# A change to a kernel

A Trainium2 kernel in Tile for eight cores. Each change is traced through the code before it is run; then its result is given, and at the end why.

## The inputs

From the reference program:

~~~python
D_MODEL = 2048
BATCH = 1
SEQ = 256
DEPTH = 1
N_MIXERS = 2
EPS = 1e-6
ML_HEADS = 8
ML_DQK = 128
ML_DV = 256
ML_CHUNK = 64
GATE_CAP = 15.0
SW_HEADS = 32
SW_KV_HEADS = 4
SW_HEAD_DIM = 64
SW_WINDOW = 128
SW_BLOCK = 128
D_FF = 5632
CONV_WIDTH = 3
kernel_name = "hybrid_mlstm_swa_convffn_adaln"
_drawn_inputs = setup_float32
def setup_float32(seed: int = 0) -> dict:
    key = jax.random.key(0)
    ks = jax.random.split(key, 24)
    D, F = D_MODEL, D_FF
    H = ML_HEADS
    ml_in = 2 * H * ML_DQK + 2 * H * ML_DV + 2 * H
    sw_in = (SW_HEADS + 2 * SW_KV_HEADS) * SW_HEAD_DIM
    def nrm(k, shape, scale):
        return jax.random.normal(k, shape, jnp.float32) * scale
    f_bias = jnp.linspace(3.0, 6.0, H, dtype=jnp.float32)
    gate_bias = jnp.concatenate([nrm(ks[4], (H,), 0.1), f_bias + nrm(ks[5], (H,), 0.1)])
    return {
        "x": nrm(ks[0], (BATCH, SEQ, D), 1.0),
        "c": nrm(ks[1], (BATCH, D), 1.0),
        "l0_w_mod": nrm(ks[2], (D, 6 * D), 0.5 * D ** -0.5),
        "l0_b_mod": nrm(ks[3], (6 * D,), 0.01),
        "l0_w_in": nrm(ks[6], (D, ml_in), D ** -0.5),
        "l0_gate_bias": gate_bias,
        "l0_h_norm": 1.0 + nrm(ks[7], (H * ML_DV,), 0.02),
        "l0_w_out": nrm(ks[8], (H * ML_DV, D), (H * ML_DV) ** -0.5),
        "l0_w_up": nrm(ks[9], (D, 2 * F), D ** -0.5),
        "l0_conv_w": nrm(ks[10], (CONV_WIDTH, 2 * F), CONV_WIDTH ** -0.5),
        "l0_conv_b": nrm(ks[11], (2 * F,), 0.01),
        "l0_w_down": nrm(ks[12], (F, D), F ** -0.5),
        "l1_w_mod": nrm(ks[13], (D, 6 * D), 0.5 * D ** -0.5),
        "l1_b_mod": nrm(ks[14], (6 * D,), 0.01),
        "l1_w_qkv": nrm(ks[15], (D, sw_in), D ** -0.5),
        "l1_q_norm": 1.0 + nrm(ks[16], (SW_HEAD_DIM,), 0.02),
        "l1_k_norm": 1.0 + nrm(ks[17], (SW_HEAD_DIM,), 0.02),
        "l1_sinks": nrm(ks[18], (SW_HEADS,), 1.0),
        "l1_w_out": nrm(ks[19], (SW_HEADS * SW_HEAD_DIM, D), (SW_HEADS * SW_HEAD_DIM) ** -0.5),
        "l1_w_up": nrm(ks[20], (D, 2 * F), D ** -0.5),
        "l1_conv_w": nrm(ks[21], (CONV_WIDTH, 2 * F), CONV_WIDTH ** -0.5),
        "l1_conv_b": nrm(ks[22], (2 * F,), 0.01),
        "l1_w_down": nrm(ks[23], (F, D), F ** -0.5),
    }
def setup_float32(seed=0):
    import zlib
    import numpy as np
    out = dict(_drawn_inputs(seed))
    spreads = {}
    factors = {'l0_b_mod': 4.938, 'l0_h_norm': 78.974, 'l0_conv_b': 87.613}
    for name, (base, spread) in spreads.items():
        noise = np.random.default_rng([zlib.crc32(name.encode()), seed]).standard_normal(out[name].shape)
        drawn = base * np.exp(spread * noise) if base else spread * noise
        out[name] = __import__('jax').numpy.asarray(drawn.astype(out[name].dtype))
    for name, factor in factors.items():
        out[name] = (out[name] * factor).astype(out[name].dtype)
    return out
def setup_inputs():
    return {k: jnp.asarray(v).astype(jnp.bfloat16) for k, v in setup_float32(0).items()}
~~~

## The kernel

This version passes the check below.

~~~python
import concourse.bass as bass
import concourse.tile as tile
from concourse import mybir
from concourse.libnrt import PhysicalAddress, get_dma_mask_from_physical, logical_to_physical_core_id
from concourse.masks import make_identity
BF = mybir.dt.bfloat16
F32 = mybir.dt.float32
ACT = mybir.ActivationFunctionType
ALU = mybir.AluOpType
D = 2048
S = 256
NH = 8
DK = 128
DV = 256
FF = 5632
FC = FF // 8
KT = D // 128
EPS = 1e-6
CAP = 15.0
GROUPS = [list(range(8))]
def input_shard_spec():
    return {}
def kernel(tc, ins, outs):
    nc = tc.nc
    with nc.allow_non_contiguous_dma(reason="per-core column slices"), nc.allow_low_precision(
        reason="bf16 operands"
    ):
        _body(tc, nc, ins, outs[0])
def _body(tc, nc, ins, out):
    x_d = ins["x"]
    w_mod = ins["l0_w_mod"]
    w_in = ins["l0_w_in"]
    w_out = ins["l0_w_out"]
    w_up = ins["l0_w_up"]
    w_down = ins["l0_w_down"]
    pe, act, dve, pool, sp = nc.tensor, nc.scalar, nc.vector, nc.gpsimd, nc.sync
    ET = mybir.EngineType
    with (
        tc.sbuf_pool(name="per", bufs=1) as per,
        tc.sbuf_pool(name="wk", bufs=2) as wk,
        tc.sbuf_pool(name="wmp", bufs=3) as wmp,
        tc.psum_pool(name="pm", bufs=5) as pm,
        tc.psum_pool(name="pt", bufs=3) as pt,
        tc.manual_schedule(engines={ET.PE, ET.Activation, ET.DVE, ET.Pool, ET.SP}),
    ):
        def P(shape, dt, name):
            return per.tile(shape, dt, name=name)
        ev0 = P([128, 8, 20], F32, "ev0")
        ev1 = [P([128, 8, 2, 128], BF, f"ev1_{h}") for h in range(2)]
        U = 129
        NU = 2 * U + 2
        ev2 = P([128, 2, 8, NU], BF, "ev2")
        PIECES = [(0, 0, 256), (1, 0, 128), (1, 128, 128)]
        ev3 = [P([128, 8, n], BF, f"ev3_{i}") for i, (_, _, n) in enumerate(PIECES)]
        ev4 = [P([128, 8, 256], BF, f"ev4_{t}") for t in range(2)]
        qkx = P([128, 3, S], BF, "qkx")
        shared = [ev0, qkx, *ev1, ev2, *ev3, *ev4]
        history = []
        last = [4]
        held = []
        def load(dst, src, depth=4):
            depth = last[0] = max(depth, last[0] - 1)
            i = sp.dma_start(out=dst, in_=src)
            while held:
                tc.add_manual_dep(i.ins, held.pop(), mybir.DependencyInfo(
                    mybir.DependencyClass.Sync, mybir.DependencyReason.DATA), reason="let an exchange go first")
            if len(history) >= depth:
                tc.add_manual_dep(i.ins, history[-depth], mybir.DependencyInfo(
                    mybir.DependencyClass.Sync, mybir.DependencyReason.DATA), reason="bounded load queue")
            history.append(i.ins.name)
        c16 = P([16, 128], BF, "c16")
        act.dma_start(out=c16[:], in_=ins["c"][0, :].rearrange("(k p) -> k p", p=128))
        xr = per.tile([128, 2, D], BF, name="xr", tag="big8")
        def load_x(t):
            for h in range(2):
                load(xr[:, t, h * 1024:(h + 1) * 1024], x_d[0, t * 128:(t + 1) * 128, h * 1024:(h + 1) * 1024])
        load_x(0)
        load_x(1)
        pid = nc.partition_id(engines=[ET.SP, ET.Pool, ET.DVE])
        act.preload_act_table_set("natural_log_exp_and_others")
        wmod_v = w_mod.rearrange("(k p) (s n) -> p k s n", p=128, s=6)
        def load_mod_part(w, seg, k, end, step):
            while k < end:
                n = KT - k if KT - k == 4 else step
                load(w[:, k:k + n, :], wmod_v[:, k:k + n, seg, bass.ds(pid * 256, 256)])
                k += n
        def load_mod(seg, step=4, end=KT):
            w = wmp.tile([128, KT, 256], BF, name=f"wm{seg}", tag="wm")
            load_mod_part(w, seg, 0, end, step)
            return w
        wsc1 = load_mod(1)
        wsh1 = load_mod(0)
        idb = P([128, 128], BF, "idb")
        make_identity(nc, idb[:])
        st = P([14, 128], BF, "st")
        pool.dma_start(out=st[0:12, :], in_=ins["l0_b_mod"].rearrange("(s n) -> s n", s=6)[:, bass.ds(pid * 256, 256)]
                       .rearrange("s (j p) -> s j p", p=128))
        pool.dma_start(out=st[12:14, :], in_=ins["l0_h_norm"][bass.ds(pid * 256, 256)].rearrange("(j p) -> j p", p=128))
        gb = P([128, 2], BF, "gb")
        pool.dma_start(out=gb[:], in_=ins["l0_gate_bias"].rearrange("(a h) -> a h", h=8)[:, bass.ds(pid, 1)]
                       .rearrange("a h -> (a h)").partition_broadcast(128))
        win_v = w_in.rearrange("(k p) n -> p k n", p=128)
        mine0 = P([128, 20], F32, "mine0")
        pool.dma_start(out=mine0[:, 4:20].bitcast(BF).rearrange("p (k n) -> p k n", k=2),
                       in_=win_v[:, bass.ds(pid * 2, 2), 6144:6160])
        xs = P([128, 2, 256], BF, "xs")
        for t in range(2):
            pool.tensor_copy(xs[:, t, :], xr[:, t, bass.ds(pid * 256, 256)])
        epst = P([128, 1], F32, "epst")
        dve.memset(epst[:], EPS)
        idf = P([128, 128], F32, "idf")
        make_identity(nc, idf[:])
        maskT = P([128, 128], BF, "maskT")
        dve.memset(maskT[:], 0.0)
        pool.affine_select(out=maskT[:], in_=maskT[:], compare_op=ALU.is_ge, fill=-30000.0,
                           base=0, pattern=[[1, 128]], channel_multiplier=-1)
        tri = P([128, 128], BF, "tri")
        dve.memset(tri[:], 1.0)
        pool.affine_select(out=tri[:], in_=tri[:], compare_op=ALU.is_ge, fill=0.0,
                           base=0, pattern=[[1, 128]], channel_multiplier=-1)
        zer = P([128, 512], BF, "zer")
        dve.memset(zer[:], 0.0)
        win = per.tile([128, KT * 784], BF, name="win", tag="win")
        wqk = win[:, KT * 16:KT * 272].rearrange("p (k n) -> p k n", k=KT)
        wv = win[:, KT * 272:KT * 528].rearrange("p (k n) -> p k n", k=KT)
        wo = win[:, KT * 528:KT * 784].rearrange("p (k n) -> p k n", k=KT)
        qk0 = (pid // 2) * 256 + (pid % 2) * 1024
        def load_qk(k0, k1):
            for k in range(k0, k1, 2):
                load(wqk[:, k:k + 2, :], win_v[:, k:k + 2, bass.ds(qk0, 256)], 7)
        load_qk(0, 10)
        wout = P([128, KT, 256], BF, "wout")
        wu = P([128, 2, KT, 512], BF, "wu")
        wuc = P([128, 2, KT, 256], BF, "wuc")
        wup_v = w_up.rearrange("(k p) (a n) -> p k a n", p=128, a=2)
        def load_up(c, a, chunks):
            for k, n in chunks:
                dst = wu[:, a, k:k + n, c * 256:(c + 1) * 256] if c < 2 else wuc[:, a, k:k + n, :]
                load(dst, wup_v[:, k:k + n, a, bass.ds(pid * FC + min(c * 256, FC - 256), 256)])
        wd = per.tile([128, 6, D], BF, name="wd", tag="win")
        def load_rest():
            for c in range(3):
                for a in range(2):
                    if c or a:
                        load_up(c, a, [(k, 4) for k in range(0, KT, 4)])
            for k in range(6):
                lo = 64 if k == 5 else 0
                for h in range(1 if lo else 2):
                    w = D if lo else D // 2
                    load(wd[lo:128, k, h * w:(h + 1) * w],
                         w_down[bass.ds(pid * FC + k * 128, 128 - lo), h * w:(h + 1) * w])
            return load_mod(5)
        v1 = P([128, 2, 256], BF, "v1")
        aT = P([128, 6, S], BF, "aT")
        onesb = P([128, 1], BF, "onesb")
        onesbb = P([128, 128], BF, "onesbb")
        negf = P([1, 128], BF, "negf")
        with tc.collective(replica_groups=GROUPS, shared_outs=[b[:] for b in shared], sems=14) as cc:
            sems = list(cc.sems)
            def exchange(dst, src, pattern, rearrange=False):
                sem = sems.pop(0)
                kw = dict(rearrange=pattern) if rearrange else dict(repeat=pattern)
                cc.remote_dma_broadcast_einops(dst, src, remote_sem=sem, **kw)
                cc.wait_inc(sem, 16, acquire=[dst])
            def point_to_point(target, dst, src, engines):
                sem = sems.pop(0)
                for arm in tc.SwitchCoreId([ET.Pool], n=512):
                    rank = arm.logical % 8
                    to = logical_to_physical_core_id(arm.logical - rank + target(rank), arm.node_id_4, trn_type="TRN2")
                    mask, n = 0, 0
                    for e in range(16):
                        if n < engines and get_dma_mask_from_physical(arm.pa.phys, to) >> e & 1:
                            mask, n = mask | 1 << e, n + 1
                    assert n == engines
                    pa = PhysicalAddress.from_phys(to, node_id=arm.node_id_4)
                    cc.remote_dma(dst(rank), src(rank), remote_sem=sem, pid=pa.pnc, routing_id=pa.rid, dma_engine_mask=mask)
                return sem
            pc = pt.tile([128, 16], BF, name="pc", tag="t")
            pe.transpose(pc[:], c16[:], idb[0:16, 0:16])
            ce = wk.tile([128, 16], F32, name="ce")
            act.activation(ce[:], pc[:], ACT.Exp, scale=-1.0)
            dve.tensor_scalar(ce[:], ce[:], 1.0, None, ALU.add)
            dve.reciprocal(ce[:], ce[:])
            sc = P([128, 16], BF, "sc")
            scf = P([128, 16], F32, "scf")
            dve.tensor_tensor(scf[:], ce[:], pc[:], ALU.mult)
            dve.tensor_copy(sc[:], scf[:])
            dve.memset(onesb[:], 1.0)
            dve.memset(onesbb[:], 1.0)
            dve.memset(negf[:], -1.0)
            dve.memset(aT[0:64, 5, :], 0.0)
            xnT = P([128, KT, S], BF, "xnT")
            def warm(n):
                pw = pt.tile([128, 512], F32, name="pw", tag="t")
                for _ in range(n):
                    pe.matmul(pw[:], idb[:], zer[:], start=True, stop=True)
            def gemv_start(w):
                ps = [pt.tile([128, 1], F32, name="pg", tag="t") for _ in range(2)]
                for g in range(4):
                    gemv_part(ps, w, g)
                return ps
            def gemv_part(ps, w, g):
                for j in range(2):
                    for k in range(4 * g, 4 * g + 4):
                        pe.matmul(ps[j][:], w[:, k, j * 128:(j + 1) * 128], sc[:, k:k + 1], start=k == 0, stop=k == KT - 1)
            def gemv_end(ps, dst, seg):
                for j in range(2):
                    b = cols[:, seg * 2 + j:seg * 2 + j + 1]
                    if j:
                        act.activation(dst[:, j:j + 1], ps[j][:], ACT.Identity, bias=b)
                    else:
                        i = dve.tensor_scalar(dst[:, j:j + 1], ps[j][:], b, None, ALU.add)
                return i.ins.name
            def gemv(w, dst, seg):
                ps = pt.tile([128, 2], F32, name="pg", tag="t")
                for j in range(2):
                    for k in range(KT):
                        pe.matmul(ps[:, j:j + 1], w[:, k, j * 128:(j + 1) * 128], sc[:, k:k + 1], start=k == 0, stop=k == KT - 1)
                dve.tensor_tensor(dst, ps[:], cols[:, seg * 2:seg * 2 + 2], ALU.add)
            def squares(t):
                ss = wk.tile([128, 2], F32, name="ss")
                for h in range(2):
                    junk = xnT[:, 12:16, :].rearrange("p k t -> p (k t)")
                    act.activation(junk, xr[:, t, h * 1024:(h + 1) * 1024], ACT.Square, accum_out=ss[:, h:h + 1])
                return ss
            def root(ss):
                s1 = wk.tile([128, 1], F32, name="s1")
                dve.tensor_tensor(s1[:], ss[:, 0:1], ss[:, 1:2], ALU.add)
                act.activation(s1[:], s1[:], ACT.Ln, scale=1.0 / D, bias=epst[:])
                act.activation(s1[:], s1[:], ACT.Exp, scale=-0.5)
                return s1
            def normalise(t, h, s1):
                dve.tensor_scalar(xr[:, t, h * 512:(h + 1) * 512], xr[:, t, h * 512:(h + 1) * 512], s1[:], None, ALU.mult)
            def trans(t, k):
                px = pt.tile([128, 4, 128], BF, name="px", tag="t")
                for i in range(4):
                    pe.transpose(px[:, i, :], xr[:, t, (k + i) * 128:(k + i + 1) * 128], idb[:])
                return px
            def evac_x(t, g, px, eng=dve):
                dst = xnT[:, 4 * g:4 * g + 4, t * 128:(t + 1) * 128]
                if eng is act:
                    act.activation(dst, px[:], ACT.Copy)
                else:
                    dve.tensor_copy(dst, px[:])
            cols = P([128, 14], F32, "cols")
            pst = pt.tile([128, 14], BF, name="pst", tag="t")
            warm(6)
            pe.transpose(pst[:], st[:], idb[0:14, 0:14])
            s1 = root(squares(0))
            dve.tensor_copy(cols[:], pst[:])
            dve.tensor_scalar(cols[:, 2:4], cols[:, 2:4], 1.0, None, ALU.add)
            dve.tensor_scalar(cols[:, 8:10], cols[:, 8:10], 1.0, None, ALU.add)
            ss1 = squares(1)
            for g in range(4):
                normalise(0, g, s1)
            pxs0 = []
            for g in range(4):
                pxs0.append(trans(0, 4 * g))
                if g == 2:
                    s1 = root(ss1)
                if g > 0:
                    evac_x(0, g - 1, pxs0[g - 1])
            for g in range(4):
                normalise(1, g, s1)
                if g == 0:
                    evac_x(0, 3, pxs0[3])
            pg0 = gemv_start(wsc1)
            pg1 = [pm.tile([128, 1], F32, name="pg", tag="m") for _ in range(2)]
            for g in range(3):
                evac_x(1, g, trans(1, 4 * g), act if g == 1 else dve)
                if g == 0:
                    gemv_end(pg0, mine0[:, 2:4], 1)
                gemv_part(pg1, wsh1, g)
            gemv_part(pg1, wsh1, 3)
            last_mod = gemv_end(pg1, mine0[:, 0:2], 0)
            evac_x(1, 3, trans(1, 12))
            warm(3)
            exchange(ev0[:], mine0[:], "R p f -> S p R f")
            held.append(last_mod)
            load_qk(10, KT)
            for k in range(0, KT, 4):
                load(wv[:, k:k + 4, :], win_v[:, k:k + 4, bass.ds(2048 + pid * 256, 256)])
            for k in range(0, KT, 4):
                load(wo[:, k:k + 4, :], win_v[:, k:k + 4, bass.ds(4096 + pid * 256, 256)])
            wout_v = w_out.rearrange("(k p) n -> p k n", p=128)
            for k, n in ((0, 3), (3, 3), (6, 3), (9, 3), (12, 4)):
                load(wout[:, k:k + n, :], wout_v[:, k:k + n, bass.ds(pid * 256, 256)], 5)
            wmg1 = load_mod(2)
            wsc2 = load_mod(4, 3, 12)
            ccol = P([44, 128], BF, "ccol")
            pool.memset(ccol[:], 0.0)
            for j in range(4):
                src = (ins["l0_conv_w"][j] if j < 3 else ins["l0_conv_b"]).rearrange("(a f) -> a f", a=2)
                r0 = j * 11
                pool.dma_start(out=ccol[r0:r0 + 10, :], in_=src[:, bass.ds(pid * FC, 640)].rearrange("a (t p) -> a t p", p=128))
                pool.dma_start(out=ccol[r0 + 10:r0 + 11, :], in_=src[:, bass.ds(pid * FC + 640, 64)])
            hmT = xnT
            def modulate(eng, dst, src, k):
                r, j = k // 2, k % 2
                if eng is act:
                    act.activation(dst, src, ACT.Identity, scale=ev0[:, r, 2 + j:3 + j], bias=ev0[:, r, j:j + 1])
                else:
                    eng.tensor_scalar(dst, src, ev0[:, r, 2 + j:3 + j], ev0[:, r, j:j + 1], ALU.mult, ALU.add)
            pgt = [pt.tile([128, 16], F32, name=f"pgt{t}", tag="t") for t in range(2)]
            pq = [pm.tile([128, S], F32, name=f"pq{a}", tag="m") for a in range(2)]
            for k in range(KT):
                modulate(act if k % 3 == 2 else dve, hmT[:, k, :], xnT[:, k, :], k)
                for t in range(2):
                    pe.matmul(pgt[t][:], hmT[:, k, t * 128:(t + 1) * 128], ev0[:, k // 2, 4 + k % 2 * 8:12 + k % 2 * 8].bitcast(BF), start=k == 0, stop=k == KT - 1)
                for a in range(2):
                    pe.matmul(pq[a][:], wqk[:, k, a * 128:(a + 1) * 128], hmT[:, k, :], start=k == 0, stop=k == KT - 1)
            gq = P([128, 2, 2], F32, "gq")
            for t in range(2):
                dve.tensor_tensor(gq[:, t, :], pgt[t][:].rearrange("p (a h) -> p a h", a=2)[:, :, bass.ds(pid, 1)]
                                  .rearrange("p a h -> p (a h)"), gb[:], ALU.add)
            act.activation(qkx[:, 0, :], pq[0][:], ACT.Copy, scale=DK ** -0.25)
            dve.tensor_scalar(qkx[:, 2, :], pq[1][:], DK ** -0.25, None, ALU.mult)
            swap = point_to_point(lambda rank: rank ^ 1, lambda rank: qkx[:, 1, :], lambda rank: qkx[:, 2 - 2 * (rank & 1), :], 16)
            cc.wait_inc(swap, 16, acquire=[qkx[:, 1, :]])
            pv = [pm.tile([128, 256], F32, name=f"pv{t}", tag="m") for t in range(2)]
            def v_proj(u0, u1):
                for k in range(2 * u0, 2 * u1):
                    for t in range(2):
                        pe.matmul(pv[t][:], hmT[:, k, t * 128:(t + 1) * 128], wv[:, k, :], start=k == 0, stop=k == KT - 1)
            v_proj(0, 4)
            gf = gq[:].rearrange("p t c -> p (t c)")
            ge = P([128, 4], F32, "ge")
            act.activation(ge[:], gf, ACT.Exp, scale=-2.0 / CAP)
            dve.tensor_scalar(ge[:], ge[:], 1.0, None, ALU.add)
            dve.reciprocal(ge[:], ge[:])
            gc = P([128, 2, 2], F32, "gc")
            dve.tensor_scalar(gc[:].rearrange("p t c -> p (t c)"), ge[:], 2 * CAP, -CAP, ALU.mult, ALU.add)
            ef = P([128, 2], F32, "ef")
            act.activation(ef[:], gc[:, :, 1], ACT.Exp, scale=-1.0)
            nlf = P([128, 2], F32, "nlf")
            act.activation(nlf[:], ef[:], ACT.Ln, bias=1.0)
            pcs = pt.tile([128, 2], F32, name="pcs", tag="t")
            nlp = P([128, 2, 2], BF, "nlp")
            dve.tensor_copy(nlp[:, 0, :], nlf[:])
            dve.tensor_tensor(nlp[:, 1, :], nlf[:], nlp[:, 0, :], ALU.subtract)
            for i in range(2):
                pe.matmul(pcs[:], tri[:], nlp[:, i, :], start=i == 0, stop=False)
            for i in range(2):
                pe.matmul(pcs[:, 1:2], onesbb[:], nlp[:, i, 0:1], start=False, stop=i == 1)
            acol = P([128, 2], F32, "acol")
            dve.tensor_tensor(acol[:], pcs[:], gc[:, :, 0], ALU.add)
            nF = P([128, 2], F32, "nF")
            dve.tensor_copy(nF[:], pcs[:])
            v_proj(4, 6)
            qT = P([128, S], BF, "qT")
            kT = P([128, S], BF, "kT")
            dve.tensor_copy(qT[:], qkx[:, bass.ds(pid % 2, 1), :].rearrange("p a t -> p (a t)"))
            dve.tensor_copy(kT[:], qkx[:, bass.ds(pid % 2 + 1, 1), :].rearrange("p a t -> p (a t)"))
            psc = pm.tile([128, 3, 128], F32, name="psc", tag="m")
            TS = ((0, 0), (1, 0), (1, 1))
            par = pt.tile([1, 256], F32, name="par", tag="t")
            for t in range(2):
                pe.transpose(par[:, t * 128:(t + 1) * 128], acol[:, t:t + 1], idf[:])
            mrow = P([1, 256], BF, "mrow")
            dve.tensor_tensor_scan(out=mrow[:], data0=zer[0:1, 0:256], data1=par[:], initial=0.0, op0=ALU.max, op1=ALU.max)
            v_proj(6, 7)
            for i, (t, s) in enumerate(TS):
                pe.matmul(psc[:, i, :], kT[:, s * 128:(s + 1) * 128], qT[:, t * 128:(t + 1) * 128], start=True, stop=True)
            v_proj(7, 8)
            for t in range(2):
                act.activation(v1[:, t, :], pv[t][:], ACT.Copy)
            dms = {}
            for t, s in TS:
                pdm = pt.tile([128, 128], F32, name="pdm", tag="t")
                if s == t:
                    pe.matmul(pdm[:], idb[:], maskT[:], start=True, stop=False)
                pe.matmul(pdm[:], negf[:], mrow[:, t * 128:(t + 1) * 128], start=s != t, stop=True)
                dm = P([128, 128], F32, f"dm{t}{s}")
                act.activation(dm[:], pdm[:], ACT.Exp, bias=acol[:, s:s + 1])
                dms[t, s] = dm
            po = [pm.tile([128, 2, 128], F32, name="po", tag="m")]
            def o_proj(t, u0, u1):
                for u in range(u0, u1):
                    j, k = u // KT, u % KT
                    pe.matmul(po[t][:, j, :], wo[:, k, j * 128:(j + 1) * 128], hmT[:, k, t * 128:(t + 1) * 128],
                              start=k == 0, stop=k == KT - 1)
            o_proj(0, 0, 8)
            pcl = pt.tile([128, 2, 2], BF, name="pcl", tag="t")
            for t in range(2):
                pe.transpose(pcl[:, t, 0:1], mrow[:, t * 128:(t + 1) * 128], idb[0:1, 0:1])
            ptl = {}
            for i, (t, s) in enumerate(TS):
                w = P([128, 128], BF, f"ptl{t}{s}")
                dve.tensor_tensor(w[:], dms[t, s][:], psc[:, i, :], ALU.mult)
                ptl[t, s] = w
            em = P([128, 2], F32, "em")
            dve.tensor_tensor(em[:], nF[:], pcl[:, :, 0], ALU.subtract)
            act.activation(em[:], em[:], ACT.Exp)
            o_proj(0, 8, 16)
            pn = [pm.tile([128, 256], F32, name=f"pn{t}", tag="m") for t in range(2)]
            pden = pt.tile([128, 2], F32, name="pden", tag="t")
            ssq = P([128, 2], F32, "ssq")
            for t in range(2):
                for s in range(t + 1):
                    pe.matmul(pden[:, t:t + 1], ptl[t, s][:], onesb[:], start=s == 0, stop=s == t)
            for t in range(2):
                for s in range(t + 1):
                    pe.matmul(pn[t][:], ptl[t, s][:], v1[:, s, :], start=s == 0, stop=s == t)
            o_proj(0, 16, 32)
            rd = P([128, 2], F32, "rd")
            dve.scalar_tensor_tensor(rd[:], pden[:], -1.0, em[:], ALU.mult, ALU.max)
            dve.tensor_tensor(rd[:], rd[:], pden[:], ALU.max)
            dve.scalar_tensor_tensor(rd[:], rd[:], EPS, rd[:], ALU.mult, ALU.mult)
            msq = P([128, 2], F32, "msq")
            def head_norm(t):
                jk = wk.tile([128, 256], BF, name="jk")
                act.activation(jk[:], pn[t][:], ACT.Square, accum_out=ssq[:, t:t + 1])
                act.activation(msq[:, t:t + 1], ssq[:, t:t + 1], ACT.Ln, scale=1.0 / DV, bias=rd[:, t:t + 1])
                act.activation(msq[:, t:t + 1], msq[:, t:t + 1], ACT.Exp, scale=-0.5)
                og = wk.tile([128, 256], BF, name="og")
                dve.tensor_scalar(og[:], pn[t][:], msq[:, t:t + 1], None, ALU.mult)
                return og
            last_turn = []
            def turn(og):
                pog = pt.tile([128, 2, 128], BF, name="pog", tag="t")
                for j in range(2):
                    pe.transpose(pog[:, j, :], og[:, j * 128:(j + 1) * 128], idb[:])
                w = wk.tile([128, 2, 128], BF, name="ogT")
                for j in range(2):
                    i = dve.tensor_scalar(w[:, j, :], pog[:, j, :], cols[:, 12 + j:13 + j], None, ALU.mult)
                last_turn.append(i.ins.name)
                return w
            def gate(t):
                eo = wk.tile([128, 2, 128], F32, name="eo")
                act.activation(eo[:], po[t][:], ACT.Exp, scale=-1.0)
                act.activation(eo[:], eo[:], ACT.Ln, bias=1.0)
                sg = wk.tile([128, 2, 128], BF, name="sgo")
                act.activation(sg[:], eo[:], ACT.Exp, scale=-1.0)
                return sg
            def send_o(t, ogT, sg):
                o1 = P([128, 2, 128], BF, f"o1_{t}")
                i = dve.tensor_tensor(o1[:], ogT[:], sg[:], ALU.mult)
                exchange(ev1[t][:], o1[:], "R p j f -> S p R j f")
                return i.ins.name
            xsT = P([128, 2, S], BF, "xsT")
            pxs = pt.tile([128, 2, S], BF, name="pxs", tag="t")
            for j in range(2):
                for t in range(2):
                    pe.transpose(pxs[:, j, t * 128:(t + 1) * 128], xs[:, t, j * 128:(j + 1) * 128], idb[:])
            po.append(pm.tile([128, 2, 128], F32, name="po", tag="m"))
            og0 = head_norm(0)
            sg0 = gate(0)
            o_proj(1, 0, 6)
            ogT0 = turn(og0)
            send_o(0, ogT0, sg0)
            held.append(last_turn[0])
            load_mod_part(wsc2, 4, 12, KT, 4)
            dve.tensor_copy(xsT[:], pxs[:])
            og1 = head_norm(1)
            g1 = P([128, 2], F32, "g1")
            sc2 = P([128, 2], F32, "sc2")
            o_proj(1, 6, 32)
            gemv(wmg1, g1[:], 2)
            ogT1 = turn(og1)
            sg1 = gate(1)
            held.append(send_o(1, ogT1, sg1))
            wsh2 = load_mod(3, 3)
            load_up(0, 0, [(0, 3), (3, 3)])
            ccols = P([128, 44], F32, "ccols")
            pcc = pt.tile([128, 44], BF, name="pcc", tag="t")
            pe.transpose(pcc[:], ccol[:], idb[0:44, 0:44])
            dve.tensor_copy(ccols[:], pcc[:])
            wsum = P([128, 11], F32, "wsum")
            dve.tensor_tensor(wsum[:], ccols[:, 0:11], ccols[:, 11:22], ALU.add)
            dve.tensor_tensor(wsum[:], wsum[:], ccols[:, 22:33], ALU.add)
            warm(1)
            def cw(tap, ft):
                return ccols[:, tap * 11 + ft:tap * 11 + ft + 1]
            x1T = [P([128, 2, 128], F32, f"x1T{t}") for t in range(2)]
            hf = [P([128, NU], BF, f"hf{t}") for t in range(2)]
            dve.memset(hf[0][:, 0:2 * U].rearrange("p (j n) -> p j n", j=2)[:, :, 128], 0.0)
            x1 = [P([128, 256], F32, f"x1_{t}") for t in range(2)]
            py = []
            def w_out_proj(t, j, k0=0, k1=KT):
                if j == 0 and k0 == 0:
                    py.append([pm.tile([128, 128], F32, name="py", tag="m") for _ in range(2)])
                for k in range(k0, k1):
                    pe.matmul(py[t][j][:], wout[:, k, j * 128:(j + 1) * 128], ev1[t][:, k // 2, k % 2, :],
                              start=k == 0, stop=k == KT - 1)
            def residual_sum(t):
                sq = wk.tile([128, 2, 128], BF, name="sq")
                prs = pt.tile([128, 1], F32, name="prs", tag="t")
                for j in range(2):
                    dve.scalar_tensor_tensor(x1T[t][:, j, :], py[t][j][:], g1[:, j:j + 1],
                                             xsT[:, j, t * 128:(t + 1) * 128], ALU.mult, ALU.add)
                    act.activation(sq[:, j, :], x1T[t][:, j, :], ACT.Square)
                sqs[t] = (sq, prs)
            sqs = {}
            def scale_hf(t):
                dve.tensor_scalar(hf[t][:, 0:128], x1T[t][:, 0, :], sc2[:, 0:1], None, ALU.mult)
                act.activation(hf[t][:, U:U + 128], x1T[t][:, 1, :], ACT.Copy, scale=sc2[:, 1:2])
            def send_hf(t):
                sq, prs = sqs[t]
                for j in range(2):
                    pe.matmul(prs[:], sq[:, j, :], onesb[:], start=j == 0, stop=j == 1)
                dve.tensor_copy(hf[t][:, 2 * U:2 * U + 1], prs[:])
                held.append(dve.tensor_tensor(hf[t][:, 2 * U + 1:2 * U + 2], prs[:], hf[t][:, 2 * U:2 * U + 1], ALU.subtract).ins.name)
                exchange(ev2[:, t], hf[t][:], "R p f -> S p R f")
            def residual(t):
                pxx = pt.tile([128, 256], F32, name="pxx", tag="t")
                for j in range(2):
                    pe.transpose(pxx[:, j * 128:(j + 1) * 128], x1T[t][:, j, :], idf[:])
                act.activation(x1[t][:], pxx[:], ACT.Copy)
            rb = P([128, S], F32, "rb")
            def rstd():
                tot = wk.tile([128, 2], F32, name="tot")
                dve.reduce_sum(tot[:], ev2[:, :, :, 2 * U:2 * U + 2], axis=mybir.AxisListType.XY)
                act.activation(tot[:], tot[:], ACT.Ln, scale=1.0 / D, bias=epst[:])
                act.activation(tot[:], tot[:], ACT.Exp, scale=-0.5)
                dg = wk.tile([128, 2, S], BF, name="dg", bufs=1)
                for t in range(2):
                    c = slice(t * 128, (t + 1) * 128)
                    dve.tensor_scalar(dg[:, 0, c], idf[:], tot[:, t:t + 1], None, ALU.mult)
                    dve.scalar_tensor_tensor(dg[:, 1, c], idf[:], tot[:, t:t + 1], dg[:, 0, c], ALU.mult, ALU.subtract)
                return dg
            def spread(dg):
                prb = pt.tile([128, S], F32, name="prb", tag="t")
                for i in range(2):
                    pe.matmul(prb[:], onesbb[:], dg[:, i, :], start=i == 0, stop=i == 1)
                act.activation(rb[:], prb[:], ACT.Copy)
            w_out_proj(0, 0)
            w_out_proj(0, 1)
            residual_sum(0)
            gemv(wsc2, sc2[:], 4)
            scale_hf(0)
            w_out_proj(1, 0, 0, 14)
            send_hf(0)
            load_up(0, 0, [(6, 3)])
            w_out_proj(1, 0, 14)
            w_out_proj(1, 1)
            residual_sum(1)
            gemv(wsh2, hf[1][:, 0:258].rearrange("p (j n) -> p j n", j=2)[:, :, 128], 3)
            scale_hf(1)
            send_hf(1)
            load_up(0, 0, [(9, 3), (12, 4)])
            wmg2 = load_rest()
            residual(0)
            residual(1)
            wux = P([128, KT, 2, 64], BF, "wux")
            zz = [P([128, 2 + S], BF, f"zz{ft}") for ft in range(11)]
            bs = P([128, 11], F32, "bs")
            pus = {}
            gates = {}
            acs = {}
            pool.memset(wd[0:64, 5, :], 0.0)
            def weights(ft, k):
                if ft == 10:
                    return wux[:, k].rearrange("p a n -> p (a n)")
                a, i = ft // 5, ft % 5
                return wu[:, a, k, i * 128:(i + 1) * 128] if i < 4 else wuc[:, a, k, 64:192]
            def mm_up(ft, k):
                pe.matmul(pus[ft][:], weights(ft, k), ev2[:, :, k // 2, (k % 2) * U:(k % 2) * U + U],
                          start=k == 0, stop=k == KT - 1)
            def mm_up_half(ft, t, k):
                pe.matmul(halves[ft][t][:], weights(ft, k), ev2[:, t, k // 2, (k % 2) * U:(k % 2) * U + U],
                          start=k == 0, stop=k == KT - 1)
            def new_up(ft, pool=pm):
                pus[ft] = pool.tile([128, 2, U], F32, name="pu", tag="m" if pool is pm else "t")
            halves = {}
            def evac(ft):
                z = zz[ft]
                if ft in halves:
                    for t in range(2):
                        dve.tensor_tensor(z[:, 2 + t * 128:130 + t * 128], halves[ft][t][:, 0:128],
                                          rb[:, t * 128:(t + 1) * 128], ALU.mult)
                    sh = halves[ft][1][:, 128:129]
                else:
                    dve.tensor_tensor(z[:, 2:258].rearrange("p (t n) -> p t n", t=2), pus[ft][:, :, 0:128],
                                      rb[:].rearrange("p (t n) -> p t n", t=2), ALU.mult)
                    sh = pus[ft][:, 1, 128:129]
                ac = wk.tile([128, S], F32, name="ac", bufs=4)
                acs[ft] = ac
                act.activation(bs[:, ft:ft + 1], sh, ACT.Identity, scale=wsum[:, ft:ft + 1], bias=cw(3, ft))
                act.activation(z[:, 0:2], sh.to_broadcast([128, 2]), ACT.Copy, scale=-1.0)
                act.activation(ac[:], z[:, 2:258], ACT.Identity, scale=cw(2, ft), bias=bs[:, ft:ft + 1])
            def tap(ft, i):
                z, ac = zz[ft], acs[ft]
                dve.scalar_tensor_tensor(ac[:], z[:, i:i + S], cw(i, ft), ac[:], ALU.mult, ALU.add)
            def gate_of(ft):
                r = slice(64, 128) if ft == 10 else slice(0, 128)
                sg = P([128, S], BF, f"sg{ft}")
                act.activation(sg[r, :], acs[ft][0:r.stop - r.start, :], ACT.Silu)
                gates[ft] = sg
            def product(ft):
                ac = acs[ft]
                if ft < 10:
                    dve.tensor_tensor(aT[:, ft - 5, :], gates[ft - 5][:], ac[:], ALU.mult)
                else:
                    dve.tensor_tensor(aT[64:128, 5, :], gates[10][64:128, :], ac[64:128, :], ALU.mult)
            convs = []
            products = []
            def finish_conv(between=lambda: None):
                ft = convs.pop(0) if convs else None
                if ft is not None:
                    tap(ft, 1)
                between()
                if ft is not None:
                    tap(ft, 0)
                    if ft < 5 or ft == 10:
                        gate_of(ft)
                while products:
                    product(products.pop(0))
                if ft is not None and ft >= 5:
                    products.append(ft)
            g2 = P([128, 2], F32, "g2")
            g2p = P([128, 2, 2], BF, "g2p")
            g2b = P([128, 256], F32, "g2b")
            def g2_gemv():
                gemv(wmg2, g2[:], 5)
                dve.tensor_copy(g2p[:, 0, :], g2[:])
                dve.tensor_tensor(g2p[:, 1, :], g2[:], g2p[:, 0, :], ALU.subtract)
            def g2_spread():
                pgb = pt.tile([128, 256], F32, name="pgb", tag="t")
                for j in range(2):
                    for i in range(2):
                        pe.matmul(pgb[:, j * 128:(j + 1) * 128], g2p[:, i, j:j + 1].to_broadcast([128, 128]), idb[:],
                                  start=i == 0, stop=i == 1)
                dve.tensor_copy(g2b[:], pgb[:])
            def extra(eng, a, k0, k1):
                for k in range(k0, k1, 4):
                    eng.tensor_copy(wux[:, k:k + 4, a], wuc[:, a, k:k + 4, 192:256])
            for ft in (0, 1):
                halves[ft] = [pm.tile([128, U], F32, name="pu", tag="m") for _ in range(2)]
            for t, k0, k1 in ((0, 0, 9), (1, 0, 9), (0, 9, 12), (1, 9, 12), (0, 12, 16), (1, 12, 16)):
                if (t, k0) == (0, 9):
                    dg = rstd()
                    act.preload_act_table_set("silu_and_others")
                for k in range(k0, k1):
                    for ft in (0, 1):
                        mm_up_half(ft, t, k)
            for ft in (5, 6):
                new_up(ft, pt)
            for k in range(KT):
                for ft in (5, 6):
                    mm_up(ft, k)
                if k == 1:
                    spread(dg)
            for ft in (0, 1):
                evac(ft)
                convs.append(ft)
            finish_conv()
            finish_conv()
            for ft in (5, 6):
                evac(ft)
                convs.append(ft)
            finish_conv()
            for ft in (2, 3, 7, 8, 4, 9, 10):
                if ft == 4:
                    extra(pool, 0, 0, 16)
                if ft == 9:
                    extra(dve, 1, 0, 16)
                new_up(ft)
                for k in range(KT):
                    mm_up(ft, k)
                finish_conv(lambda: evac(ft))
                convs.append(ft)
            while convs or products:
                finish_conv()
            part_ = per.tile([128, 2 * D], BF, name="part", tag="big8")
            part, o = [], 0
            for _, _, n in PIECES:
                part.append(part_[:, o:o + 8 * n].rearrange("p (s c) -> p s c", s=8))
                o += 8 * n
            KD = [0, 1, 2, 3, 4, 5]
            def down_bank(t, b, ks, pd):
                for k in ks:
                    rhs = wd[:, k, :].rearrange("p (s c) -> p s c", s=8)[:, :, b * 64:(b + 1) * 64]
                    pe.matmul(pd[:].rearrange("p (s c) -> p s c", s=8), aT[:, k, t * 128:(t + 1) * 128], rhs,
                              start=k == KD[0], stop=k == KD[-1])
            def down_out(t, b, pd, eng):
                i = 0 if t == 0 else 1 + b // 2
                dst = part[i][:, :, b * 64 - PIECES[i][1]:b * 64 - PIECES[i][1] + 64]
                src = pd[:].rearrange("p (s c) -> p s c", s=8)
                if eng is act:
                    act.activation(dst, src, ACT.Copy)
                else:
                    dve.tensor_copy(dst, src)
            def send_part(i):
                exchange(ev3[i][:], part[i], "R p S f -> S p R f", rearrange=True)
            def final_sum(i):
                n = PIECES[i][2]
                if i < 2:
                    f = wk.tile([128, n], F32, name="f0", bufs=1)
                    dve.reduce_sum(f[:], ev3[i][:].rearrange("p r f -> p f r"), axis=mybir.AxisListType.X)
                else:
                    f = pt.tile([128, n], F32, name="pf", tag="t")
                    for r in range(8):
                        pe.matmul(f[:], idb[:], ev3[i][:, r, :], start=r == 0, stop=r == 7)
                return f
            fin = [P([128, 256], BF, f"fin{t}") for t in range(2)]
            def final_part(i, f):
                t, c, n = PIECES[i]
                f1 = wk.tile([128, 256], F32, name="f1")
                dve.tensor_tensor(f1[:, 0:n], f[:], g2b[:, c:c + n], ALU.mult)
                dve.tensor_tensor(fin[t][:, c:c + n], f1[:, 0:n], x1[t][:, c:c + n], ALU.add)
            banks = [pm.tile([128, 512], F32, name="pd", tag="m") for _ in range(4)]
            for k in KD:
                for b in range(4):
                    down_bank(0, b, [k], banks[b])
            for b in range(4):
                down_out(0, b, banks[b], act if b % 2 else dve)
            send_part(0)
            def store(t, arrived=lambda: None):
                with tc.If(pid == 0):
                    arrived()
                    sp.dma_start(out=out[0, t * 128:(t + 1) * 128, :], in_=ev4[t][:].rearrange("p r f -> p (r f)"))
            for b in range(4):
                pd = pm.tile([128, 512], F32, name="pd", tag="m")
                down_bank(1, b, KD, pd)
                down_out(1, b, pd, act)
                if b == 0:
                    g2_gemv()
                if b == 1:
                    send_part(1)
                    s0 = final_sum(0)
                    g2_spread()
                    final_part(0, s0)
                if b == 2:
                    exchange(ev4[0][:], fin[0][:], "R p f -> S p R f")
                if b == 3:
                    send_part(2)
            store(0)
            final_part(1, final_sum(1))
            arrivals = []
            def send_out(c, n):
                sem = point_to_point(lambda rank: 0, lambda rank: ev4[1][:, rank, c:c + n],
                                     lambda rank: fin[1][:, c:c + n], 8)
                arrivals.append((sem, ev4[1][:, :, c:c + n]))
            send_out(0, 128)
            final_part(2, final_sum(2))
            send_out(128, 128)
            store(1, lambda: [cc.wait_inc(sem, 64, acquire=[dst]) for sem, dst in arrivals])
~~~

## The check

Each version is built for the chip and then run in the instruction-level simulator with its race detector on. The run must end, and the outputs must be finite and agree with the reference within bounds. A version can fail by a data race, a semaphore race, a deadlock, NaN or inf, wrong values, a read of memory that it has not written, or a refusal by the build. The simulator fills memory that was never written with NaN and refuses most reads of bytes that still belong to an earlier tile. Tile gives a tile its slot at its first write; tiles of one tag take their slots in the order in which the code first writes them, while other ready work may be reordered; a deadlock over slots is found when the kernel is built. The race detector takes semaphore waits and drains, with what follows from them, as order. Queue order serves between TensorE's matmuls and transposes, except in the row-tile case below; on another engine it does not order a compute instruction's write after an earlier compute instruction's read, whatever the distance. It also counts as data races, when nothing orders them, two engines on one PSUM bank and 32-partition quadrant, reads included; two matmuls from different row tiles of one tiling mode into one bank and quadrant; and two Pool instructions in which different Q7 cores both read or both write the same 16 partitions, the cores being counted from each operand's start partition. A wait on an engine's compute instruction covers its earlier compute instructions. Most reads of SBUF or PSUM bytes last written under another tensor's name are refused, padding included.

## Change 1, to the kernel above

~~~diff
--- before.py
+++ after.py
@@ -216,7 +216,7 @@
                 for j in range(2):
                     for k in range(KT):
                         pe.matmul(ps[:, j:j + 1], w[:, k, j * 128:(j + 1) * 128], sc[:, k:k + 1], start=k == 0, stop=k == KT - 1)
-                dve.tensor_tensor(dst, ps[:], cols[:, seg * 2:seg * 2 + 2], ALU.add)
+                return dve.tensor_tensor(dst, ps[:], cols[:, seg * 2:seg * 2 + 2], ALU.add).ins.name
             def squares(t):
                 ss = wk.tile([128, 2], F32, name="ss")
                 for h in range(2):
@@ -459,8 +459,7 @@
             ogT1 = turn(og1)
             sg1 = gate(1)
             held.append(send_o(1, ogT1, sg1))
-            wsh2 = load_mod(3, 3)
-            load_up(0, 0, [(0, 3), (3, 3)])
+            wsh2 = load_mod(3, 4, 8)
             ccols = P([128, 44], F32, "ccols")
             pcc = pt.tile([128, 44], BF, name="pcc", tag="t")
             pe.transpose(pcc[:], ccol[:], idb[0:44, 0:44])
@@ -494,13 +493,14 @@
             def scale_hf(t):
                 dve.tensor_scalar(hf[t][:, 0:128], x1T[t][:, 0, :], sc2[:, 0:1], None, ALU.mult)
                 act.activation(hf[t][:, U:U + 128], x1T[t][:, 1, :], ACT.Copy, scale=sc2[:, 1:2])
-            def send_hf(t):
+            def squares_sum(t):
                 sq, prs = sqs[t]
                 for j in range(2):
                     pe.matmul(prs[:], sq[:, j, :], onesb[:], start=j == 0, stop=j == 1)
-                dve.tensor_copy(hf[t][:, 2 * U:2 * U + 1], prs[:])
-                held.append(dve.tensor_tensor(hf[t][:, 2 * U + 1:2 * U + 2], prs[:], hf[t][:, 2 * U:2 * U + 1], ALU.subtract).ins.name)
-                exchange(ev2[:, t], hf[t][:], "R p f -> S p R f")
+                return dve.tensor_copy(hf[t][:, 2 * U:2 * U + 2].bitcast(F32), prs[:]).ins.name
+            def send_hf(t, after):
+                held.append(after)
+                exchange(ev2[:, t].bitcast(F32), hf[t][:].bitcast(F32), "R p f -> S p R f")
             def residual(t):
                 pxx = pt.tile([128, 256], F32, name="pxx", tag="t")
                 for j in range(2):
@@ -509,7 +509,7 @@
             rb = P([128, S], F32, "rb")
             def rstd():
                 tot = wk.tile([128, 2], F32, name="tot")
-                dve.reduce_sum(tot[:], ev2[:, :, :, 2 * U:2 * U + 2], axis=mybir.AxisListType.XY)
+                dve.reduce_sum(tot[:], ev2[:, :, :, 2 * U:2 * U + 2].bitcast(F32), axis=mybir.AxisListType.XY)
                 act.activation(tot[:], tot[:], ACT.Ln, scale=1.0 / D, bias=epst[:])
                 act.activation(tot[:], tot[:], ACT.Exp, scale=-0.5)
                 dg = wk.tile([128, 2, S], BF, name="dg", bufs=1)
@@ -528,19 +528,20 @@
             residual_sum(0)
             gemv(wsc2, sc2[:], 4)
             scale_hf(0)
-            w_out_proj(1, 0, 0, 14)
-            send_hf(0)
-            load_up(0, 0, [(6, 3)])
-            w_out_proj(1, 0, 14)
+            send_hf(0, squares_sum(0))
+            load_mod_part(wsh2, 3, 8, KT, 4)
+            load_up(0, 0, [(0, 4), (4, 4), (8, 4)])
+            w_out_proj(1, 0)
             w_out_proj(1, 1)
             residual_sum(1)
-            gemv(wsh2, hf[1][:, 0:258].rearrange("p (j n) -> p j n", j=2)[:, :, 128], 3)
             scale_hf(1)
-            send_hf(1)
-            load_up(0, 0, [(9, 3), (12, 4)])
+            residual(0)
+            squares_sum(1)
+            residual(1)
+            warm(4)
+            send_hf(1, gemv(wsh2, hf[1][:, 0:258].rearrange("p (j n) -> p j n", j=2)[:, :, 128], 3))
+            load_up(0, 0, [(12, 4)])
             wmg2 = load_rest()
-            residual(0)
-            residual(1)
             wux = P([128, KT, 2, 64], BF, "wux")
             zz = [P([128, 2 + S], BF, f"zz{ft}") for ft in range(11)]
             bs = P([128, 11], F32, "bs")
@@ -626,8 +627,8 @@
                     eng.tensor_copy(wux[:, k:k + 4, a], wuc[:, a, k:k + 4, 192:256])
             for ft in (0, 1):
                 halves[ft] = [pm.tile([128, U], F32, name="pu", tag="m") for _ in range(2)]
-            for t, k0, k1 in ((0, 0, 9), (1, 0, 9), (0, 9, 12), (1, 9, 12), (0, 12, 16), (1, 12, 16)):
-                if (t, k0) == (0, 9):
+            for t, k0, k1 in ((0, 0, 12), (1, 0, 12), (0, 12, 16), (1, 12, 16)):
+                if (t, k0) == (0, 12):
                     dg = rstd()
                     act.preload_act_table_set("silu_and_others")
                 for k in range(k0, k1):
~~~

### Trace

1. The hunks in order.
 - `gemv` returns the name of its closing `tensor_tensor`; no buffer changes.
 - `wsh2 = load_mod(3, 4, 8)` replaces `load_mod(3, 3)`, and two `load_up` chunks leave that place. This touches tag "wm", `wu`, and the SP load chain.
 - `send_hf` splits into `squares_sum` (prs to `hf` columns 258:260 as one F32) and `send_hf(t, after)`, which exchanges F32 views of `hf` and `ev2`.
 - `rstd` sums F32 views instead of bf16 pairs.
 - The order around the two sends changes: `residual(0)` and `residual(1)` move up, `warm(4)` is added, the `wsh2` gemv moves later, and loads are regrouped. Tags "t" and "m" are touched.
 - The up-projection split becomes 12/12/4/4 with `rstd` at (0, 12).

2. Are the F32 views legal? NU = 2·129+2 = 260 bf16 = 520 bytes, which is 130 words.
 - Column 258 starts at byte 516 = 4·129, so an aligned fp32 write results. The Trainium skill's SBUF page requires a start at a multiple of the element size, and 516 meets it.
 - In `ev2` of [128, 2, 8, 260], the row for (t, r) starts at (8t+r)·520 bytes: 0, 520, and 7800 for the last. All are multiples of 4.
 - `ev2[:, t].bitcast(F32)` is [128, 8, 130] and `hf[t][:].bitcast(F32)` is [128, 130]. The pattern "R p f -> S p R f" still matches, with f = 130.
 - Both sides share one dtype, so the DMA does not cast.

3. Is every byte of `hf` written before it is sent as words?
 - `hf[0]`: 0..127 by DVE, 129..256 by ACT, 128 and 257 by the memset through the j view (128 and 129+128), and 258..259 by `dve.tensor_copy(hf[t][:, 2 * U:2 * U + 2].bitcast(F32), prs[:])`.
 - `hf[1]`: the same, with 128 and 257 from `gemv(wsh2, ...)`. That call is an argument of `send_hf(1, ...)`, so it is evaluated before the exchange inside it is traced.
 - `squares_sum(1)` runs two lines above. The 260 columns are covered in both tiles, under the same tile name.

4. Could the word view produce NaN? A pair of finite bf16 values read as F32 takes its exponent from the upper half, so it is finite. The F32 sum's low half might look like a bf16 NaN, but columns 258:260 are no longer read as bf16: `mm_up` and `mm_up_half` stop at column 257 of a row ((k%2)·129+129 ≤ 258), and `rstd` reads F32.

5. `rstd` shapes: `ev2[:, :, :, 258:260].bitcast(F32)` is [128, 2, 8, 1], with word steps 1040, 130 and 1, and start word 129. Axis XY collapses 8·1 and leaves [128, 2], matching `tot`. The value is the sum over 8 cores of fp32 partial sums; the earlier high/low split approximated the same number.

6. Waits around the moved DVE work: the old subtract read `hf` back after the copy, and that instruction is gone. The exchange still reads all of `hf`, so it depends on the copy, the two scalings and the gemv add. `mine0`, written as BF by a DMA and sent as F32, is an existing mix of views on one tile.

7. Loads of `wsh2`. `load_mod(3, 4, 8)`: k=0 (KT−k=16, n=4), k=4 (n=4), stop at 8. Then `load_mod_part(wsh2, 3, 8, KT, 4)`: k=8 (n=4), k=12 (n=4). All 16 k are covered before the gemv.
 - "wm" first writes go wm1, wm0, wm2, wm4, wm3, wm5 over three slots. wm3 reuses wm0's, long consumed; wm5 reuses wm2's, consumed by `gemv(wmg1, ...)`.
 - `wu` a=0, c=0: chunks 0, 4, 8, then 12, each n=4. Complete; `load_rest` skips c=0, a=0.

8. Can the `held` edges close a cycle? After `send_hf(0, ...)`, `held` has one name, the prs copy; the next load (wsh2 k=8) waits for it. That copy needs `w_out_proj(0, *)` and `gemv(wsc2)`, whose loads stand earlier on SP. After `send_hf(1, ...)` the held name is the wsh2 gemv's add, and the load that waits is `load_up(0, 0, [(12, 4)])`. The gemv needs only wsh2's four chunks, already earlier on SP. PE meets no weight from a blocked load: chunk 12 of `wu` is first used after that gemv. The bound through `history[-depth]` points backward only.

9. Slots of tag "t" (three banks). First writes: pg (wsc2), prs0, pxx0, prs1, pxx1, pw, pg (wsh2).
 - pg(wsc2) ends with the DVE add, prs0 with its copy, pxx0 with an ACT copy, and prs1 with its DVE copy.
 - prs1 takes pg's slot, pxx1 takes prs0's, and pw and pg(wsh2) take those of pxx0 and prs1. Each reader precedes the new writer in program order and needs nothing later.
 - The tile() call for prs1 comes before pxx0's, but a slot is given at first write.
 - `pw` has no reader and frees after its four matmuls. ft 5 and 6 later take two "t" slots and prb the third.

10. PSUM "m": py0 pair, py1 pair, then four `halves`. The py tiles end at `residual_sum`, which precedes the halves. `w_out_proj(1, 0)` runs k 0..15 in one group, with start at 0 and stop at 15.

11. gemv's two groups share a bank: j=0 finishes its 16 matmuls before j=1's start clears the bits. Its written column keeps its data, so the sequence is sound.

12. Up loop: (0,0,12), (1,0,12), (0,12,16), (1,12,16) gives each half k 0..15 once, with start at 0 and stop at 15, each in its own bank. `dg` is set at (0, 12), before `spread(dg)`. ACT has finished its Copy work on `x1`; Copy belongs to every table set, and rstd's Ln and Exp precede the silu preload.

13. Semaphores: `send_hf` still takes one per call, in unchanged order, and no exchange is added. No tile is added either, so SBUF is unchanged.

14. Weighing: no fault was found. The riskiest new access is the F32 exchange and its read in `rstd`. The strides (130 words, start word 129) and the complete coverage of `hf` close it. A remaining doubt is how the builder accepts a bf16-to-F32 view of a two-element strided slice, which no printed line decides. The forecast is that the version passes.

Verdict before the run: it passes the check (chance of passing: 89 in 100).

### Result

The version passed the check.

## Why change 1 passed

A near version produced NaN or inf:

~~~text
concourse.bass_interp.WorkerFailure: Worker process crashed during simulation: 3 (exit code 1), 5 (exit code 1), 6 (exit code 1), 7 (exit code 1), 8 (exit code 1)
Worker 3 raised bass_rust.NonfiniteError: hf0_1287 has 1 nan elements, 0.0030048076923076925%
(The other workers' errors are in this exception's `raised`, and on stderr.)
~~~

From that version to this one:

~~~diff
--- before.py
+++ after.py
@@ -501,5 +501,5 @@
             def send_hf(t, after):
                 held.append(after)
-                exchange(ev2[:, t], hf[t][:], "R p f -> S p R f")
+                exchange(ev2[:, t].bitcast(F32), hf[t][:].bitcast(F32), "R p f -> S p R f")
             def residual(t):
                 pxx = pt.tile([128, 256], F32, name="pxx", tag="t")
~~~

The change packs an fp32 sum into two bf16 columns: `dve.tensor_copy(hf[t][:, 2 * U:2 * U + 2].bitcast(F32), prs[:])`. The low half of that word is arbitrary mantissa bits. Read alone as bf16 it is NaN whenever its eight exponent bits are all ones and its fraction is not zero, although the fp32 value is finite.

The near version sent `hf[t][:]` as bf16. Its message, `hf0_1287 has 1 nan elements, 0.0030048076923076925%`, fits this: 128·260 = 33280 elements, and 1/33280 is that percentage. The element's position is not printed, but only the low half in column 258 fits. A NaN in columns 0 to 257 would still reach the up-projection matmuls as bf16, and one in column 259 would leave the F32 word itself not finite; the version that differs only in the exchange's dtype passed.

Here `exchange(ev2[:, t].bitcast(F32), hf[t][:].bitcast(F32), ...)` moves the same 520 bytes per partition as 130 words, so the sum is seen whole. The other words pair two finite bf16 values and take their exponent from the upper one, so they are finite. `rstd` reads the pair as F32, and the matmuls stop at column 257. The deciding rule, that the simulator checks an operand in the dtype it is accessed as, comes from the message and the two versions. The copied bytes are the same either way, so a chip would likely give the same result (not run).

The trace in hindsight. Step 4 decided it: it saw that the sum's low half "might look like a bf16 NaN" and that no bf16 reader of columns 258:260 remains. It named `mm_up`, `mm_up_half` and `rstd` as readers; step 2 had already put the exchange, the reader that failed in the near version, in F32.

Step 9 recounts correctly: prs1's tile() call is in `residual_sum(1)`, but its first write, in `squares_sum(1)`, follows pxx0's. With three slots prs1 is fourth and takes pg's, and pxx1 takes prs0's.

Two details are false, without weight for the verdict. Step 3 puts `squares_sum(1)` "two lines above" the send; `residual(1)` and `warm(4)` stand between, so it is three. Step 13 says "No tile is added", but `warm(4)` adds a `pw` tile in PSUM, which step 9 itself counts; that SBUF is unchanged is true.

The pass settles step 14's doubt about the builder accepting the two-element view.

To carry over. When an fp32 value is stored in two bf16 columns, check that every later access of those columns, the exchange's source and destination included, views them as fp32, and that the start byte is a multiple of 4.
